# A change to a kernel

A Trainium2 kernel in raw Bass. Each change is traced through the code before it is run; then its result is given, and at the end why.

## The inputs

From the reference program:

~~~python
D_MODEL = 1024
BATCH = 1
SEQ = 1024
DEPTH = 1
DEC_BATCH = 8
DEC_SEQ = 4
PAST_LEN = 2048
PAGE_SIZE = 128
HEAD_DIM = 64
ATTN_HEADS = D_MODEL // HEAD_DIM
KV_HEADS = ATTN_HEADS // 4
GQA_GROUP = ATTN_HEADS // KV_HEADS
WINDOW = 128
N_BUCKETS = 32
MAX_DISTANCE = 128
RET_HEADS = 4
RET_DV = D_MODEL // RET_HEADS
RET_DK = RET_DV // 2
RET_CHUNK = 128
ROPE_BASE = 10000.0
IN_WIDTH = (ATTN_HEADS + 2 * KV_HEADS) * HEAD_DIM + RET_HEADS * (2 * RET_DK + 2 * RET_DV) + 2 * D_MODEL
N_GROUPS = 4
EXPERTS_PER_GROUP = 8
N_EXPERTS = N_GROUPS * EXPERTS_PER_GROUP
TOP_K = 2
EXPERT_FF = D_MODEL // 2
MOE_BLOCK = 128
NORM_EPS = 1e-6
NEG_INF = -1e30
kernel_name = 'hybrid_swa_sink_retention_hmoe_step'
_drawn_inputs = setup_inputs
def setup_inputs(seed: int = 0) -> dict:
    key = jax.random.key(seed)
    ks = jax.random.split(key, 24)
    def nrm(k, shape, scale):
        return jax.random.normal(k, shape, jnp.float32) * scale
    attn_w = ATTN_HEADS * HEAD_DIM
    ret_w = RET_HEADS * RET_DV
    return {
        'x_prompt': nrm(ks[0], (BATCH, SEQ, D_MODEL), 1.0),
        'x_sample': nrm(ks[1], (DEC_BATCH, DEC_SEQ, D_MODEL), 1.0),
        'cache_k': nrm(ks[2], (DEPTH, DEC_BATCH, WINDOW, KV_HEADS, HEAD_DIM), 1.0),
        'cache_v': nrm(ks[3], (DEPTH, DEC_BATCH, WINDOW, KV_HEADS, HEAD_DIM), 1.0),
        'state_ret': nrm(ks[4], (DEPTH, DEC_BATCH, RET_HEADS, RET_DK, RET_DV), 0.3),
        'norm_mix': 1.0 + nrm(ks[5], (DEPTH, D_MODEL), 0.02),
        'w_in': nrm(ks[6], (DEPTH, D_MODEL, IN_WIDTH), D_MODEL ** -0.5),
        'attn_sink': nrm(ks[7], (DEPTH, ATTN_HEADS), 0.5),
        'rel_bias': nrm(ks[8], (N_BUCKETS, ATTN_HEADS), 0.5),
        'w_branch_attn': nrm(ks[9], (DEPTH, attn_w, D_MODEL), attn_w ** -0.5),
        'w_branch_ret': nrm(ks[10], (DEPTH, ret_w, D_MODEL), ret_w ** -0.5),
        'w_out': nrm(ks[11], (DEPTH, D_MODEL, D_MODEL), D_MODEL ** -0.5),
        'norm_ffn': 1.0 + nrm(ks[12], (DEPTH, D_MODEL), 0.02),
        'w_router_group': nrm(ks[13], (DEPTH, D_MODEL, N_GROUPS), D_MODEL ** -0.5),
        'b_router_group': nrm(ks[14], (DEPTH, N_GROUPS), 0.01),
        'w_router_expert': nrm(ks[15], (DEPTH, D_MODEL, N_EXPERTS), D_MODEL ** -0.5),
        'b_router_expert': nrm(ks[16], (DEPTH, N_EXPERTS), 0.01),
        'w_gate': nrm(ks[17], (DEPTH, N_EXPERTS, D_MODEL, EXPERT_FF), D_MODEL ** -0.5),
        'w_up': nrm(ks[18], (DEPTH, N_EXPERTS, D_MODEL, EXPERT_FF), D_MODEL ** -0.5),
        'w_down': nrm(ks[19], (DEPTH, N_EXPERTS, EXPERT_FF, D_MODEL), EXPERT_FF ** -0.5),
        'norm_final': 1.0 + nrm(ks[20], (D_MODEL,), 0.02),
    }
def setup_inputs(seed=0):
    import zlib
    import numpy as np
    out = dict(_drawn_inputs(seed))
    spreads = {}
    factors = {'attn_sink': 8.0, 'b_router_expert': 4.257, 'norm_final': 2.948}
    for name, (base, spread) in spreads.items():
        noise = np.random.default_rng([zlib.crc32(name.encode()), seed]).standard_normal(out[name].shape)
        drawn = base * np.exp(spread * noise) if base else spread * noise
        out[name] = __import__('jax').numpy.asarray(drawn.astype(out[name].dtype))
    for name, factor in factors.items():
        out[name] = (out[name] * factor).astype(out[name].dtype)
    return out
~~~

## The kernel

This version passes the check below. Parts that the changes do not touch are left out, as marked.

~~~python
import math
from collections import namedtuple
from contextlib import ExitStack
import numpy as np
import concourse.bass as bass
from concourse import mybir
F32 = mybir.dt.float32
F32R = mybir.dt.float32r
I32 = mybir.dt.int32
U32 = mybir.dt.uint32
ACT = mybir.ActivationFunctionType
ALU = mybir.AluOpType
AX = mybir.AxisListType.X
ds = bass.ds
P = 128
D = 1024
KT = D // P
# ... lines 18 to 25 left out
KVH, GQA = 4, 4
# ... lines 27 to 35 left out
C_Q, C_K, C_V = 0, 1024, 1280
# ... lines 37 to 52 left out
def constants():
    c = {}
    c["ident"] = np.eye(P, dtype=np.float32)
# ... lines 56 to 62 left out
    c["skew_mask"] = np.broadcast_to(np.where(ok, 0.0, NEG), (HEADS, SKEW)).astype(np.float32).copy()
# ... lines 64 to 101 left out
    c["c_decay"] = np.broadcast_to(np.exp(P * lg).astype(np.float32), (P, RH)).copy()
    c["samp_c_decay"] = np.broadcast_to(np.exp(DL * lg).astype(np.float32), (P, RH)).copy()
    c["ones"] = np.ones((P, P), np.float32)
    c["before"] = (np.arange(P)[:, None] < np.arange(P)[None]).astype(np.float32)
    c["iota"] = np.broadcast_to(np.arange(P, dtype=np.float32), (P, P)).copy()
# ... lines 107 to 111 left out
    c["groups"] = np.broadcast_to((np.arange(NE) // EPG).astype(np.float32), (P, NE)).copy()
# ... lines 113 to 128 left out
def first_loads(sp, ch, stage):
    sources = {"kv": [ch.w_in[:, :, C_K + q * P:C_K + (q + 1) * P] for q in range(3)],
               "attention": (ch.w_in[:, :, 0:P], ch.w_in[:, :, P:2 * P]),
               "branch": (ch.w_in[:, :, C_GA:C_GA + P], ch.w_in[:, :, C_GRT:C_GRT + P], ch.w_attn[:, :, 0:P]),
               "retention": (ch.w_in[:, :, C_GR:C_GR + P], ch.w_in[:, :, C_GR + P:C_GR + 2 * P]),
               "merge": (ch.w_ret[:, :, 0:P], ch.w_ret[:, :, P:2 * P]),
               "out": [ch.w_out[:, :, q * P:(q + 1) * P] for q in range(3)]}[stage]
    for slot, src in enumerate(sources):
        sp.dma_start(ch.raw[:, slot], src).then_inc(ch.w_sems[stage][slot], 16)
# ... lines 138 to 149 left out
def stage_front(nc, ch):
    sem = ch.sem
    x_in, scale_done = [sem(f"n_x{s}") for s in range(3)], sem("n_scaled")
    gain_in, sq_done, ms_done, root_done, rstd_done = sem("n_gain"), sem("n_sq"), sem("n_ms"), sem("n_root"), sem("n_rstd")
    turned, hi_done, lo_done, ident_in = sem("n_turned"), sem("n_hi"), sem("n_lo"), sem("n_ident")
    w_in, w_hi, w_lo, kv_mm, k_out, v_out, zeroed = (
        ch.w_sems["kv"] + [sem("kv_w3")], sem("kv_hi"), sem("kv_lo"), sem("kv_mm"), sem("kv_kout"), sem("kv_vout"), sem("kv_zero"))
    tb = ch.tables
    bias_mm, bias_sum = tb.bias_mm, tb.bias_sum
    q_hi, q_lo, q_mm, q_out = sem("nq_hi"), sem("nq_lo"), sem("nq_mm"), sem("nq_out")
    kd_done, kt_turned, kt_done = sem("nk_kd"), sem("nk_turned"), sem("nk_out")
    XB = 3
    with ExitStack() as st:
        sb = ch.sbuf(st)
        flat = ch.attn[:].rearrange("p k t -> p (k t)")
        xb = flat[:, 0:XB * D].rearrange("p (s d) -> p s d", s=XB)
# ... lines 166 to 172 stand in the diff
        q_banks = lambda f: [banks[3 * f + g] for g in range(3)]
        wH, wL = sb("kv_wH", [P, KT, 4 * P], F32R), sb("kv_wL", [P, KT, 4 * P], F32R)
        banks = ch.banks
        kv_bank = lambda t: banks[4 + t % 2]
        bias_bank = lambda n: banks[6 + n % 2]
        with nc.Block() as block:
            @block.sync
            def _(sp):
                def load(t):
                    m, s = rows_of(t), t % XB
                    if t >= XB:
# ... lines 184 to 196 stand in the diff
                    if t == XB + 1:
                        sp.wait_ge(w_lo, 2)
                        first_loads(sp, ch, "attention")
                sp.dma_start(ch.sinkrow[:], ch.attn_sink_row.broadcast_to([P, HEADS])).then_inc(ch.sink_in, 16)
                sp.wait_ge(w_lo, 3)
                sp.wait_ge(ch.bias_out, 16)
                first_bias = ch.raw[:, 2].rearrange("p k n -> p (k n)").rearrange("p (g n) -> p g n", g=GQA)
                for a in range(P // COPIES):
# ... lines 205 to 207 left out
                for f in range(2):
                    sp.wait_ge(q_lo, f + 1)
                    sp.dma_start(ch.raw[:, f], ch.w_in[:, :, 2 * P + f * P:2 * P + (f + 1) * P]).then_inc(ch.w_sems["attention"][f], 16)
            @block.gpsimd
            def _(pool):
# ... lines 213 to 220 left out
                for c in range(KVH):
                    for i in range(DL):
                        for par in range(2):
                            dst = tb.relx[:, c, i, :].rearrange("w (b r f j) -> w b r f j", r=2, f=2, j=DL)[:, :, par, :, i]
                            src = tb.relb[:, c * GQA:(c + 1) * GQA].rearrange("w (f r) -> w r f", r=2)[:, par:par + 1, :]
                            pool.tensor_copy(dst, src.broadcast_to([BUCKETS, DB, 2])).then_inc(tb.relx_done, 1)
                for q, (lo, hi, at) in enumerate(((0, 4, 0), (4, 8, 0), (8, 9, 4))):
# ... lines 228 to 230 left out
                    pool.tensor_copy(ch.Kd[:, at:at + hi - lo], ch.K[:, lo:hi, 0:HD].rearrange("p n (o d) -> p n o d", o=1)
                                     .broadcast_to([P, hi - lo, 2, HD])).then_inc(kd_done, 1)
            @block.scalar
            def _(act):
                def front(t):
                    m, s = rows_of(t), t % 2
                    act.wait_ge(x_in[t % XB], 16 * (t // XB + 1))
# ... lines 238 to 252 stand in the diff
                        act.wait_ge(zeroed, 2)
# ... lines 254 to 268 stand in the diff
                    back(t)
                    if t == 1:
                        act.wait_ge(bias_sum, 1)
                        act.dma_start(ch.skew.rearrange("h (q u) -> h q u", u=SKEW),
                                      ch.skew_rows[:].rearrange("h (o u) -> h o u", o=1).broadcast_to([HEADS, COPIES, SKEW])).then_inc(ch.bias_out, 16)
                    if t >= 2:
                        evacuate(t - 2)
                def queries_hi(f):
                    act.wait_ge(ch.w_sems["attention"][f], 16)
                    act.wait_ge(scale_done, 7)
                    act.activation(qH[f][:], ch.raw[:, f], ACT.Copy).then_inc(q_hi, 1)
# ... lines 280 to 283 left out
                for f in range(2):
                    act.wait_ge(q_mm, f + 1)
                    for g in range(3):
                        ins = act.activation(ch.qT[:, 0, f, g * TG:(g + 1) * TG], q_banks(f)[g][:, 0:TG], ACT.Copy, scale=HD ** -0.5)
                    ins.then_inc(q_out, 1)
            @block.vector
            def _(dve):
                def front(t):
                    m, s = rows_of(t), t % 2
                    dve.wait_ge(sq_done, t + 1)
                    dve.tensor_scalar(stat[0:m, s, 1:2], stat[0:m, s, 0:1], 1.0 / D, EPS, ALU.mult, ALU.add).then_inc(ms_done, 1)
                    dve.wait_ge(root_done, t + 1)
                    dve.reciprocal(stat[0:m, s, 3:4], stat[0:m, s, 2:3]).then_inc(rstd_done, 1)
                    dve.wait_ge(rstd_done, t + 1)
                    if t >= 2:
# ... lines 299 to 335 stand in the diff
                    dve.wait_ge(q_hi, f + 1)
                    dve.wait_ge(sq_done, NT)
                    dve.tensor_tensor(qL[f][:], ch.raw[:, f], qH[f][:].bitcast(F32), ALU.subtract).then_inc(q_lo, 1)
                def keys(q):
                    dve.wait_ge(kt_turned, q + 1)
                    w = 4 * P if q < 2 else NS
                    dve.tensor_copy(ch.kT[:, q * 4 * P:q * 4 * P + w], banks[6 + q % 2][:, 0:w]).then_inc(kt_done, 1)
# ... lines 343 to 348 left out
            def _(pe):
                def turn(t):
                    m, s = rows_of(t), t % 2
                    pe.wait_ge(scale_done, t + 1)
                    if t >= 2:
                        pe.wait_ge(lo_done, t * 2 - 2)
                    for b in range(2):
                        for k in range(4):
                            tr = pe.transpose(banks[2 * s + b][:, k * P:k * P + m], xs[0:m, s, (4 * b + k) * P:(4 * b + k + 1) * P],
                                              ch.ident[0:m, 0:m])
                        tr.then_inc(turned, 1)
                def sampled_bias(c):
                    if c:
                        pe.wait_ge(bias_sum, c)
                    for i in range(DL):
                        mm = pe.matmul(bias_bank(c + 1)[:, 0:P + NS], tb.relx[:, c, i, :], tb.shot[:, i, :], start=(i == 0), stop=(i == DL - 1))
# ... lines 365 to 378 stand in the diff
                def turn_keys(q):
                    lo, hi, at = ((0, 4, 0), (4, 8, 0), (8, 9, 4))[q]
                    pe.wait_ge(kd_done, q + 1)
                    if q == 2:
                        pe.wait_ge(kt_done, 1)
                    for t in range(hi - lo):
                        tr = pe.transpose(banks[6 + q % 2][:, t * P:(t + 1) * P], ch.Kd[:, at + t].rearrange("p o d -> p (o d)"), ch.ident[:])
# ... lines 386 to 401 stand in the diff
                        sink.then_inc(bias_mm, 1)
                    if t + 2 < NT:
                        turn(t + 2)
                    if t == NB - 1:
                        pe.wait_ge(bias_sum, KVH + 2)
                        turn_keys(0)
                for f in range(2):
# ... lines 409 to 416 left out
def stage_attention(nc, ch):
    sem = ch.sem
    w_in, stored = ch.w_sems["attention"], sem("a_stored")
    bias_in, ck_in, cv_in = [ch.bias0_in, sem("a_bias1")], sem("a_ck"), sem("a_cv")
    kd_done, vd_done, kt_turned, kt_done = sem("a_kd"), sem("a_vd"), sem("a_ktt"), sem("a_kt")
    hi_done, lo_done, q_mm, q_out = sem("a_hi"), sem("a_lo"), sem("a_qmm"), sem("a_qout")
# ... lines 423 to 437 left out
    with ExitStack() as st:
        sb = ch.sbuf(st)
        raw = ch.raw
        over_wH = nc.alloc_sbuf_tensor_at("a_S_last", [P, GQA, 2 * P], F32, offset=nc.sbuf_base)
        wH, wL = sb("a_wH", [P, 2, KT, P], F32R), sb("a_wL", [P, 2, KT, P], F32R)
        out, qT, kT, Kd = ch.attn, ch.qT, ch.kT, ch.Kd
        Vd = sb("a_Vd", [NS, 2, HD])
        bias = [raw[:, 2].rearrange("p k n -> p (k n)").rearrange("p (g n) -> p g n", g=GQA), sb("a_bias_t", [P, GQA, 2 * P])[:]]
# ... lines 446 to 463 left out
        def cols_of(m):
            return slice(P, 2 * P) if m % NB == 0 else slice(0, 2 * P)
        with nc.Block() as block:
            @block.sync
            def _(sp):
                def weights(c, f):
                    sp.wait_ge(lo_done, (c - 2) * 2 + f + 1)
                    sp.dma_start(raw[:, f], ch.w_in[:, :, c * 256 + f * P:c * 256 + (f + 1) * P]).then_inc(w_in[f], 16)
# ... lines 472 to 490 left out
                for c in range(KVH):
                    cached_values(c)
                    if c + 2 < KVH:
                        weights(c + 2, 0)
                        weights(c + 2, 1)
# ... lines 496 to 503 left out
                sp.wait_ge(lo_done, 2 * (KVH - 1))
# ... lines 505 to 509 left out
            def _(pool):
                def keys(c, q):
# ... lines 512 to 515 left out
                    tiles = slice(q * 4, min(q * 4 + 4, NT))
                    n = tiles.stop - tiles.start
                    pool.tensor_copy(Kd[:, 0:n], ch.K[:, tiles, c * HD:(c + 1) * HD].rearrange("p n (o d) -> p n o d", o=1)
                                     .broadcast_to([P, n, 2, HD])).then_inc(kd_done, 1)
                def values(c):
                    if c:
                        pool.wait_ge(z_mm, c * Z_PER)
                    pool.tensor_copy(Vd[:], ch.V[0:NS, NB, c * HD:(c + 1) * HD].rearrange("p (o d) -> p o d", o=1)
                                     .broadcast_to([NS, 2, HD])).then_inc(vd_done, 1)
                def normalize(m):
                    pool.wait_ge(rcp_done, m + 1)
                    S, w = scores_of(m), cols_of(m)
                    pool.tensor_tensor(S[:, :, w], S[:, :, w], rcp[:, m % 3, :].rearrange("p (g o) -> p g o", o=1)
                                       .broadcast_to([P, GQA, w.stop - w.start]), ALU.mult).then_inc(p_norm, 1)
# ... lines 530 to 543 left out
            def _(act):
                def split_hi(c, f):
                    act.wait_ge(w_in[f], c * 16 + 16)
                    if c >= 2:
                        act.wait_ge(q_mm, projected(c - 2, (f + 1) * CK))
                    act.activation(wH[:, f], raw[:, f], ACT.Copy).then_inc(hi_done, 1)
                def queries(c, k):
                    act.wait_ge(q_mm, projected(c, k) + 1)
                    f, g = divmod(k, CK)
                    act.activation(qT[:, (c + 1) % 2, f, g * QG:(g + 1) * QG], q_bank(k)[:, 0:QG], ACT.Copy, scale=HD ** -0.5).then_inc(q_out, 1)
                def out_evac(m):
                    c, n = divmod(m, NB)
                    act.wait_ge(o_mm, m + 1)
                    act.activation(out[:, c * 2:c * 2 + 2, n * P:(n + 1) * P],
                                   banks[6][:, 0:2 * P].rearrange("p (f i) -> p f i", f=2), ACT.Copy).then_inc(o_out, 1)
# ... lines 559 to 566 left out
                def turned_copy(m):
                    act.wait_ge(p_turned, 2 * m + 1)
                    act.activation(PT[:, 0], banks[4][:].rearrange("p (g i) -> p g i", g=GQA), ACT.Copy).then_inc(pt_hi, 1)
                def sampled(c, step):
                    act.wait_ge(z_mm, c * Z_PER + step + 1)
                    if step < 2:
                        act.activation(cKT[:, 4 * step:4 * step + 4, :], b7[:].rearrange("p (b k) -> p b k", b=4), ACT.Copy).then_inc(z_out, 1)
                    if step == 3:
                        act.activation(ZT[:, 0, :], b7[:, 0:P], ACT.Copy)
                        act.activation(ZT[0:NS, 1, :], b7[0:NS, P:2 * P], ACT.Copy).then_inc(z_out, 1)
# ... lines 577 to 603 left out
            def _(dve):
                def split_lo(c, f):
                    dve.wait_ge(hi_done, (c - 1) * 2 + f + 1)
                    dve.tensor_tensor(wL[:, f], raw[:, f], wH[:, f].bitcast(F32), ALU.subtract).then_inc(lo_done, 1)
# ... lines 608 to 611 left out
                def front(m):
                    S, s, w, c = scores_of(m), m % 3, cols_of(m), m // NB
                    heads = slice(c * GQA, (c + 1) * GQA)
                    if m % NB == 0:
                        dve.wait_ge(bias_in[c % 2], (c // 2 + 1) * BIAS_IN)
                    dve.wait_ge(s_mm, m + 1)
                    if m >= 3:
                        dve.wait_ge(p_turned, 2 * (m - 2))
                    for h in range(2):
                        ins = dve.tensor_tensor(S[:, 2 * h:2 * h + 2, w], banks[h][:].rearrange("p (g k) -> p g k", g=2)[:, :, w],
                                                bias[c % 2].rearrange("p (f r) k -> p r f k", r=2)[:, h, :, w], ALU.add)
                    ins.then_inc(s_sum, 1)
                    dve.wait_ge(s_sum, m + 1)
                    dve.tensor_reduce(nm[:, s, :], S[:, :, w], AX, ALU.max, negate=True).then_inc(m_red, 1)
                    dve.wait_ge(m_red, m + 1)
                    dve.tensor_tensor(nm[:, s, :], nm[:, s, :], negsink[:, heads], ALU.min).then_inc(nm_done, 1)
                    dve.wait_ge(nm_done, m + 1)
                    dve.tensor_tensor(dd[:, s, :], nm[:, s, :], negsink[:, heads], ALU.subtract).then_inc(d_done, 1)
                def back(m):
                    s = m % 3
                    dve.wait_ge(p_exp, m + 1)
                    dve.wait_ge(sink_exp, m + 1)
                    dve.tensor_tensor(ninv[:, s, :], rs[:, s, :], es[:, s, :], ALU.add).then_inc(den_done, 1)
                    dve.wait_ge(den_done, m + 1)
                    dve.reciprocal(rcp[:, s, :], ninv[:, s, :]).then_inc(rcp_done, 1)
# ... lines 637 to 639 left out
                def sampled_queries(c):
# ... lines 641 to 645 left out
                    for par in range(2):
                        r = slice(par * HD, (par + 1) * HD)
# ... lines 648 to 650 left out
                def sampled_scores(c):
# ... lines 652 to 658 left out
                    dve.tensor_tensor(zs[:, 2:3], zs[:, 0:1], ch.negsink_rows[:, c:c + 1], ALU.subtract).then_inc(z_d, 1)
# ... lines 660 to 667 left out
                def sampled_out(c):
                    dve.wait_ge(z_mm, c * Z_PER + 5)
                    for par in range(2):
                        r = slice(par * HD, (par + 1) * HD)
# ... lines 672 to 679 left out
                front(0)
                split_lo(1, 0)
                front(1)
                back(0)
                for c in range(KVH):
                    for n in range(NB):
                        m = c * NB + n
                        if m + 2 < NBLK:
                            front(m + 2)
# ... lines 689 to 691 left out
                        if m + 1 < NBLK:
                            back(m + 1)
# ... lines 694 to 706 left out
            def _(pe):
                def turn_keys(c, q):
# ... lines 709 to 711 left out
                    tiles = range(q * 4, min(q * 4 + 4, NT))
                    for t in tiles:
                        at = t - q * 4
                        tr = pe.transpose(b7[:, at * P:(at + 1) * P], Kd[:, at].rearrange("p o d -> p (o d)"), ch.ident[:])
                    tr.then_inc(kt_turned, 1)
                def scores(m):
# ... lines 718 to 724 left out
                    keys = slice(max(b - 1, 0) * P, (b + 1) * P)
                    for g in range(GQA):
                        r = slice((g % 2) * HD, (g % 2 + 1) * HD)
# ... lines 728 to 739 left out
                def chunk(c, k):
# ... lines 741 to 743 left out
                    pe.wait_ge(lo_done, c * 2 + f + 1)
                    for kk in range(KT):
                        cols = slice(g * QG, (g + 1) * QG)
                        mm = split_matmuls(pe, q_bank(k)[:, 0:QG], (wH[:, f, kk, :], wL[:, f, kk, :]), (ch.xH[:, kk, cols], ch.xL[:, kk, cols]),
# ... lines 748 to 814 left out
        self.ch, self.h, self.kmask, self.vcopy, self.v, self.rot, self.S0, self.skdec, self.scdec = ch, h, kmask, vcopy, v, rot, S0, skdec, scdec
# ... lines 816 to 842 left out
def branch_programs(nc, ch):
    sem = ch.sem
    KINDS = 3
    w_in = ch.w_sems["branch"]
    hi_done, lo_done, mm_done = sem("b_hi"), sem("b_lo"), sem("b_mm")
    a_hi, a_lo = sem("b_ahi"), sem("b_alo")
    ga_out, gr_out, m1_out, gr_st, m1_st = sem("b_ga"), sem("b_gr"), sem("b_m1"), sem("b_grst"), ch.m1_st
    ch.b_mm, ch.b_gr, ch.b_m1, ch.b_gr_st = mm_done, gr_out, m1_out, gr_st
    with ExitStack() as st:
        sb = ch.sbuf(st)
        assert nc.sbuf_base == ch.attn_at
        ch.g_H, ch.g_L = (nc.alloc_sbuf_tensor_at(n, [P, 2, KT, P], F32R, offset=at) for n, at in (("r_gH", ch.m1_at - 16 * D), ("r_gL", ch.m1_at - 8 * D)))
        brL, brH = sb("brL", [P, KT, T], F32R), sb("brH", [P, KT, T], F32R)
        raw = ch.raw
        wH, wL = sb("b_wH", [P, KINDS, KT, P], F32R), sb("b_wL", [P, KINDS, KT, P], F32R)
# ... lines 858 to 870 left out
        def sync(sp):
            def load(m, q):
                src = (ch.w_in[:, :, ds(m * P + C_GA, P)], ch.w_in[:, :, ds(m * P + C_GRT, P)], ch.w_attn[:, :, ds(m * P, P)])[q]
                sp.dma_start(raw[:, q], src).then_inc(w_in[q], 16)
            with sp.Fori(1, KT) as m:
                for q in range(KINDS):
                    sp.wait_ge(lo_done, m * KINDS - KINDS + q + 1)
                    apart(sp, ch)
                    load(m, q)
            sp.wait_ge(lo_done, KT * KINDS)
# ... lines 881 to 889 left out
        def scalar(act):
            def split_hi(m, q):
                act.wait_ge(w_in[q], m * 16 + 16)
                act.activation(wH[:, q], raw[:, q], ACT.Copy).then_inc(hi_done, 1)
            split_hi(0, 0)
            split_hi(0, 1)
            for k in range(KT):
                act.activation(brH[:, k, :], ch.attn[:, k, :], ACT.Copy).then_inc(a_hi, 1)
# ... lines 898 to 911 left out
            for i in range(2):
                act.wait_ge(ch.w_sems["retention"][i], 16)
                act.activation(ch.g_H[:, i], raw[:, i], ACT.Copy).then_inc(ch.r_hi, 1)
        def vector(dve):
            def split_lo(m, q):
                dve.wait_ge(hi_done, m * KINDS + q + 1)
                dve.tensor_tensor(wL[:, q], raw[:, q], wH[:, q].bitcast(F32), ALU.subtract).then_inc(lo_done, 1)
            split_lo(0, 0)
            split_lo(0, 1)
            for k in range(KT):
                dve.wait_ge(a_hi, k + 1)
                dve.tensor_tensor(brL[:, k, :], ch.attn[:, k, :], brH[:, k, :].bitcast(F32), ALU.subtract).then_inc(a_lo, 1)
            split_lo(0, 2)
            def step(m, m2, last):
# ... lines 926 to 928 left out
                else:
                    for i in range(2):
                        dve.wait_ge(ch.r_hi, i + 1)
                        dve.tensor_tensor(ch.g_L[:, i], raw[:, i], ch.g_H[:, i].bitcast(F32), ALU.subtract).then_inc(ch.r_lo, 1)
# ... lines 933 to 942 left out
        def tensor(pe):
            with pe.Fori(0, KT // 2) as j:
                for m2 in range(2):
                    m = j * 2 + m2
                    for q, free in ((0, (gr_out, m)), (1, (m1_out, m)), (2, (ga_out, m + 1))):
                        pe.wait_ge(lo_done, m * KINDS + q + 1)
# ... lines 949 to 951 left out
                        t_layout_product(pe, bank_set(m2, q), (wH[:, q], wL[:, q]), (ch.xH, ch.xL) if q < 2 else (brH, brL)).then_inc(mm_done, 1)
        return Programs(sync, gpsimd, scalar, vector, tensor)
def retention_programs(nc, ch, ret):
    sem = ch.sem
    ORDER = [(C_GR, DV, 4), (C_GR + P, DV, 5), (C_QR, DK, 0), (C_KR, DK, 1), (C_VR, DV, 2), (C_VR + P, DV, 3)]
    PIECES = len(ORDER)
# ... lines 958 to 960 left out
    before = lambda h, k=0: DVT + len(CHUNKS) * h + k
    w_in = ch.w_sems["retention"]
    tab_in, hi_done, lo_done, g_mm, sg_done, g_done = sem("r_tab"), ch.r_hi, ch.r_lo, sem("r_gmm"), sem("r_sg"), sem("r_g")
# ... lines 964 to 970 left out
    with ExitStack() as st:
        sb = ch.sbuf(st)
        raw = ch.raw
        wH, wL = sb("r_wH", [P, KT, PIECES * P], F32R), sb("r_wL", [P, KT, PIECES * P], F32R)
# ... lines 975 to 986 left out
        ch.states_at = nc.sbuf_base
        S = sb("r_S", [P, DV])
# ... lines 989 to 1000 left out
        ch.r_done, ch.s0_new, ch.p_mm, ch.r_ready = r_done, s0_new, p_mm, (v_out, rot_a, t_out)
# ... lines 1002 to 1011 left out
        def sync(sp):
# ... lines 1013 to 1018 left out
            def load(h, p):
                c0, step, _ = ORDER[p % PIECES]
                sp.wait_ge(lo_done, h * PIECES + p - 1)
                apart(sp, ch)
                sp.dma_start(raw[:, p % 2], ch.w_in[:, :, ds((h + p // PIECES) * step + c0, P)]).then_inc(w_in[p % 2], 16)
# ... lines 1024 to 1028 left out
            sp.wait_ge(lo_done, RH * PIECES)
# ... lines 1030 to 1078 left out
        def scalar(act):
            def split_hi(h, p, count):
                slot = ORDER[p][2]
                act.wait_ge(w_in[p % 2], count)
                act.activation(wH[:, :, slot * P:(slot + 1) * P], raw[:, p % 2], ACT.Copy).then_inc(hi_done, 1)
            def sigmoid(bank, f, g):
                return act.activation(gs[:, f, g * TG:(g + 1) * TG], bank[:, 0:TG], ACT.Sigmoid)
            def body(h, last):
# ... lines 1087 to 1093 left out
                def evac_v(t):
# ... lines 1095 to 1106 left out
                    act.activation(v[0:m, t % 3], banks[t % 2][0:m, 2 * P:4 * P], ACT.Copy).then_inc(v_out, 1)
                evac_v(0)
                evac_v(1)
                for t in range(NT):
                    m = rows_of(t)
                    act.wait_ge(turned, h * NT + t + 1)
                    act.activation(qkT[:, :, 0:m], banks[2][:, 0:3 * P].rearrange("p (a i) -> p a i", a=3)[:, :, 0:m], ACT.Copy).then_inc(t_out, 1)
# ... lines 1114 to 1136 left out
                    act.activation(rstd[:, 0:m], rstd[:, 0:m], ACT.Sqrt).then_inc(root_done, 1)
# ... lines 1138 to 1146 left out
        def vector(dve):
            def split_lo(h, p):
# ... lines 1149 to 1151 left out
                dve.tensor_tensor(wL[:, :, cols], raw[:, p % 2], wH[:, :, cols].bitcast(F32), ALU.subtract).then_inc(lo_done, 1)
# ... lines 1153 to 1155 left out
            def body(h, last):
# ... lines 1157 to 1187 left out
                for t in range(NT):
# ... lines 1189 to 1236 left out
                    dve.tensor_tensor(ret[:, ds(h * DVT, DVT), t * P:t * P + m], og[:, :, 0:m],
                                      rstd[:, 0:m].rearrange("p (o i) -> p o i", o=1).broadcast_to([P, DVT, m]), ALU.mult).then_inc(r_done, 1)
# ... lines 1239 to 1247 left out
        def tensor(pe):
            def body(h, last):
                def gate_chunk(k):
# ... lines 1251 to 1256 left out
                    pe.wait_ge(lo_done, (h + 1) * PIECES + f + 1)
# ... lines 1258 to 1262 left out
                def project(t, ks):
                    m = rows_of(t)
                    if ks[0] == 0:
                        if t < 2:
                            pe.wait_ge(g_done, before(h) - 1 + t)
                        else:
                            pe.wait_ge(v_out, h * NT + t - 1)
                            pe.wait_ge(rot_a, h * NT + t - 1)
                    for k in ks:
                        mm = split_matmuls(pe, banks[t % 2][0:m, :], (ch.xH[:, k, t * P:t * P + m], ch.xL[:, k, t * P:t * P + m]),
                                           (wH[:, k, 0:4 * P], wL[:, k, 0:4 * P]), k == 0, k == KT - 1)
                    if ks[-1] == KT - 1:
                        mm.then_inc(p_mm, 1)
# ... lines 1276 to 1282 left out
                pe.wait_ge(lo_done, h * PIECES + PIECES)
# ... lines 1284 to 1351 left out
            for f in range(DVT):
                pe.wait_ge(lo_done, f + 1)
# ... lines 1354 to 1358 left out
def merge_programs(nc, ch, ret):
    sem = ch.sem
    w_in, hi_done, lo_done, mm_done = ch.w_sems["merge"], sem("m_hi"), sem("m_lo"), sem("m_mm")
    r_hi, r_lo, g_in, m_in, g_mul, sum_done, mh_done, ml_done = (
        sem("m_rhi"), sem("m_rlo"), [sem("m_g0"), sem("m_g1")], [sem("m_m0"), sem("m_m1")], sem("m_gmul"), sem("m_sum"), sem("m_mh"), sem("m_ml"))
    with ExitStack() as st:
        sb = ch.sbuf(st)
        assert nc.sbuf_base == ch.ret_at
        rL, rH = sb("m_rL", [P, KT, T], F32R), sb("m_rH", [P, KT, T], F32R)
        raw = ch.raw
        wH, wL = sb("m_wH", [P, 2, KT, P], F32R), sb("m_wL", [P, 2, KT, P], F32R)
# ... lines 1370 to 1373 left out
        def rows_hi(act, k):
            act.wait_ge(ch.r_done, RH * NT if k // 2 == RH - 1 else (RH - 1) * NT)
            act.activation(rH[:, k, :], ret[:, k, :], ACT.Copy).then_inc(r_hi, 1)
        def rows_lo(dve, k):
            dve.wait_ge(r_hi, k + 1)
            dve.tensor_tensor(rL[:, k, :], ret[:, k, :], rH[:, k, :].bitcast(F32), ALU.subtract).then_inc(r_lo, 1)
        def early_scalar(act):
            act.wait_ge(w_in[0], 16)
            act.wait_ge(ch.p_mm, RH * NT)
            act.activation(wH[:, 0], raw[:, 0], ACT.Copy).then_inc(hi_done, 1)
            for k in range(EARLY_HI):
                rows_hi(act, k)
        def early_vector(dve):
            dve.wait_ge(hi_done, 1)
            dve.tensor_tensor(wL[:, 0], raw[:, 0], wH[:, 0].bitcast(F32), ALU.subtract).then_inc(lo_done, 1)
            for k in range(EARLY_LO):
                rows_lo(dve, k)
        ch.merge_early = Early(early_scalar, early_vector)
# ... lines 1392 to 1395 left out
        def sync(sp):
            with sp.Fori(1, KT // 2) as j:
                for s in range(2):
                    m = j * 2 + s
                    sp.wait_ge(lo_done, m - 1)
                    apart(sp, ch)
                    sp.dma_start(raw[:, s], ch.w_ret[:, :, ds(m * P, P)]).then_inc(w_in[s], 16)
# ... lines 1403 to 1408 left out
            sp.wait_ge(lo_done, KT)
# ... lines 1410 to 1423 left out
        def scalar(act):
            def step(j, s, last):
                m = j * 2 + s
                if not last:
                    act.wait_ge(w_in[s], j * 16 + 32)
                    act.wait_ge(mm_done, m + 1)
                    act.activation(wH[:, s], raw[:, s], ACT.Copy).then_inc(hi_done, 1)
                act.wait_ge(sum_done, m + 1)
                act.activation(ch.xH[:, ds(m, 1), :], gate[:, s:s + 1], ACT.Copy).then_inc(mh_done, 1)
            for k in range(EARLY_HI, KT):
                rows_hi(act, k)
            act.wait_ge(w_in[1], 16)
            act.activation(wH[:, 1], raw[:, 1], ACT.Copy).then_inc(hi_done, 1)
            walk(act, step)
        def vector(dve):
            def split_lo(s, count):
                dve.wait_ge(hi_done, count)
                dve.tensor_tensor(wL[:, s], raw[:, s], wH[:, s].bitcast(F32), ALU.subtract).then_inc(lo_done, 1)
            def step(j, s, last):
# ... lines 1443 to 1455 left out
                dve.tensor_tensor(ch.xL[:, ds(m, 1), :], gate[:, s:s + 1], ch.xH[:, ds(m, 1), :].bitcast(F32), ALU.subtract).then_inc(ml_done, 1)
# ... lines 1457 to 1462 left out
        def tensor(pe):
            def product(s, m, ready=None):
                pe.wait_ge(lo_done, m + 1)
                t_layout_product(pe, banks[3 * s:3 * s + 3], (wH[:, s], wL[:, s]), (rH, rL), ready).then_inc(mm_done, 1)
# ... lines 1467 to 1482 left out
def output_programs(nc, ch):
    sem = ch.sem
    w_in, hi_done, lo_done, mm_done, x_in = ch.w_sems["out"], sem("o_hi"), sem("o_lo"), sem("o_mm"), [sem("o_x0"), sem("o_x1")]
# ... lines 1486 to 1495 left out
    with ExitStack() as st:
        sb = ch.sbuf(st)
        raw = lambda q: ch.raw[:, q] if q < 3 else ch.more[:, q - 3]
        wH, wL = sb("o_wH", [P, KT, D], F32R), sb("o_wL", [P, KT, D], F32R)
        xin, x2, xn = sb("o_xin", [P, 2, D]), sb("o_x2s", [P, 2, D]), sb("o_xns", [P, 2, D])
        junk, gain = sb("o_junk", [P, D]), sb("o_gain", [P, D])
        stat, root1 = sb("o_stat", [P, 2, 4]), sb("o_root1", [1, 1])
# ... lines 1503 to 1512 left out
        iota, groups, before, ones = over("t_iota", [P, P]), over("t_groups", [P, NE]), over("t_before", [P, P]), over("t_ones", [P, P])
# ... lines 1514 to 1526 left out
        def sync(sp):
            for t in range(NT):
# ... lines 1529 to 1533 left out
                if t == 1:
                    sp.wait_ge(lo_done, KT)
# ... lines 1536 to 1580 left out
        def scalar(act):
            for q in range(KT):
                act.wait_ge(w_in[q], 16)
                act.activation(wH[:, :, q * P:(q + 1) * P], raw(q), ACT.Copy).then_inc(hi_done, 1)
            def front(t):
                m, s = rows_of(t), t % 2
                act.wait_ge(add_done, t + 1)
                act.activation(junk[0:m], x2[0:m, s], ACT.Square, accum_out=stat[0:m, s, 0:1]).then_inc(sq_done, 1)
                act.wait_ge(ms_done, t + 1)
                act.activation(stat[0:m, s, 2:3], stat[0:m, s, 1:2], ACT.Sqrt).then_inc(root_done, 1)
            def back(t):
                m = rows_of(t)
                act.wait_ge(turned, t * 2 + 1)
                act.wait_ge(r_mm, t)
                act.activation(xT[:, 0:4, 0:m], banks[4][:].rearrange("p (k i) -> p k i", k=4)[:, :, 0:m], ACT.Copy).then_inc(t_out0, 1)
# ... lines 1596 to 1615 left out
        def vector(dve):
# ... lines 1617 to 1632 left out
            def front(t):
                m, s = rows_of(t), t % 2
                dve.wait_ge(mm_done, t + 1)
                dve.wait_ge(x_in[s], 16 * (t // 2 + 1))
                if t >= 2:
                    dve.wait_ge(x2_st[s], 16 * (t // 2))
                    dve.wait_ge(sq_done, t - 1)
                for f in range(NH):
                    cols = slice(f * 512, (f + 1) * 512)
                    ins = dve.tensor_tensor(x2[0:m, s, cols], banks[2 * s + f][0:m, :], xin[0:m, s, cols], ALU.add)
                ins.then_inc(add_done, 1)
# ... lines 1644 to 1656 left out
            def back(t):
                m = rows_of(t)
                dve.wait_ge(turned, t * 2 + 2)
                dve.wait_ge(r_mm, t)
                dve.tensor_copy(xT[:, 4:8, 0:m], banks[5][:].rearrange("p (k i) -> p k i", k=4)[:, :, 0:m]).then_inc(t_out1, 1)
# ... lines 1662 to 1707 left out
            def weights(t):
                m = rows_of(t)
                dve.wait_ge(e_done, 2 * t + 2)
                done(dve.reciprocal(den[0:m, 2:3], den[0:m, 0:1]))
                done(dve.tensor_scalar(den[0:m, 3:4], den[0:m, 1:2], 1.0, None, ALU.add))
                done(dve.reciprocal(den[0:m, 3:4], den[0:m, 3:4]))
                done(dve.tensor_tensor(ch.gates[0:m, t, 0:1], den[0:m, 2:3], den[0:m, 3:4], ALU.mult))
                done(dve.tensor_tensor(ch.gates[0:m, t, 1:2], ch.gates[0:m, t, 0:1], den[0:m, 1:2], ALU.mult))
# ... lines 1716 to 1770 left out
        def tensor(pe):
            def project(t, f, half=None):
                m, s = rows_of(t), t % 2
                if t >= 2 and f == 0:
                    pe.wait_ge(add_done, t - 1)
                if t == 0:
                    pe.wait_ge(lo_done, (f + 1) * KT // NH)
                for k in range(KT) if half is None else range(half * KT // 2, (half + 1) * KT // 2):
                    rows, cols = slice(t * P, t * P + m), slice(f * 512, (f + 1) * 512)
                    mm = split_matmuls(pe, banks[2 * s + f][0:m, :], (ch.xH[:, k, rows], ch.xL[:, k, rows]),
                                       (wH[:, k, cols], wL[:, k, cols]), k == 0, k == KT - 1)
                if f == NH - 1 and half == 1:
                    mm.then_inc(mm_done, 1)
# ... lines 1784 to 1858 left out
def expert_chunk(sp, ch, kind, e, q, into=None):
# ... lines 1860 to 1876 left out
        self.ch, self.served = ch, served
# ... lines 1878 to 1889 left out
        ch = self.ch
# ... lines 1891 to 1901 left out
        ch, idx, rows = self.ch, self.idx, self.rows
# ... lines 1903 to 1947 left out
        ch, banks, rows, xT, h, hT = self.ch, self.ch.banks, self.rows, self.xT, self.h, self.hT
# ... lines 1949 to 1972 left out
class Combine:
# ... lines 1974 to 1978 left out
        self.ch, self.gain, self.served = ch, gain, served
# ... lines 1980 to 1985 left out
        self.junk, self.stat = sb("c_junk", [P, D]), sb("c_stat", [P, NT, 5])
    def place_diag(self, sb):
        self.diag = sb("c_diag", [P, len(self.ON_PE), 2, P])
    def halves(self, t):
        return [self.ch.banks[b] for b in self.ON_PE[t]]
    def sync(self, sp):
        ch = self.ch
# ... lines 1993 to 2034 left out
    def vector(self, dve):
        Y, x2, stat, gates, gain = self.Y, self.ch.x2_tiles, self.stat, self.ch.gates, self.gain
# ... lines 2037 to 2075 left out
    def tensor(self, pe):
        Y, x2, ident = self.Y, self.ch.x2_tiles, self.ch.ident
# ... lines 2078 to 2097 left out
def stage_experts(nc, ch, output, x2_at):
    sem = ch.sem
    w_in = ch.e_w_in
    w_hi, w_lo, used = ch.e_w_hi, ch.e_w_lo, {kind: sem(f"e_use{kind}") for kind in "gud"}
# ... lines 2102 to 2105 left out
    with ExitStack() as st:
        sb = ch.sbuf(st)
        raw, H, L = ch.e_raw, ch.e_H, ch.e_L
# ... lines 2109 to 2123 left out
        XT, G, U, HT, Y = banks[0:2], banks[2], banks[3], banks[4], banks[5:7]
# ... lines 2125 to 2347 left out
def hybrid_decoder_layer(nc, ins, outs, consts):
    ch = Chip()
    ch.c = consts
    k_tiles = lambda w: w.rearrange("o (k p) n -> p (o k) n", p=P)
    ch.x_prompt = ins["x_prompt"].rearrange("b t d -> (b t) d")
    ch.x_sample = ins["x_sample"].rearrange("b t d -> (b t) d")
    ch.cache_k, ch.cache_v = (ins[n].rearrange("o b w h d -> (o b) w (h d)") for n in ("cache_k", "cache_v"))
    ch.state_ret = ins["state_ret"].rearrange("o b h d e -> (o b) h d e")
    ch.norm_mix, ch.norm_ffn = ins["norm_mix"], ins["norm_ffn"]
    ch.norm_final = ins["norm_final"].rearrange("(o d) -> o d", o=1)
    ch.w_in, ch.w_attn, ch.w_ret, ch.w_out = (k_tiles(ins[n]) for n in ("w_in", "w_branch_attn", "w_branch_ret", "w_out"))
    ch.w_rg, ch.w_re = (ins[n].rearrange("o (p k) n -> p (o k) n", p=P) for n in ("w_router_group", "w_router_expert"))
    ch.b_rg, ch.b_re = ins["b_router_group"], ins["b_router_expert"]
    ch.attn_sink, ch.attn_sink_row = ins["attn_sink"].rearrange("o h -> h o"), ins["attn_sink"]
    ch.rel_bias = ins["rel_bias"]
    ch.w_gate, ch.w_up, ch.w_down = (ins[n].rearrange("o e a b -> (o e) a b") for n in ("w_gate", "w_up", "w_down"))
    ch.y_prompt = outs["y_prompt"].rearrange("b t d -> (b t) d")
    ch.y_sample = outs["y_sample"].rearrange("b t d -> (b t) d")
    ch.new_k_prompt, ch.new_v_prompt = (outs[n].rearrange("o b w h d -> (o b w) (h d)") for n in ("new_k_prompt", "new_v_prompt"))
    ch.new_k_sample, ch.new_v_sample = (outs[n].rearrange("o b w h d -> (o b) w (h d)") for n in ("new_k_sample", "new_v_sample"))
    ch.new_state_prompt = outs["new_state_prompt"].rearrange("o b h d e -> (o b h) d e")
    ch.new_state_sample = outs["new_state_sample"].rearrange("o b h d e -> (o b) h d e")
    skew = nc.dram_tensor("skew", [HEADS, COPIES * SKEW], F32).ap()
    ch.skew = skew
    ch.skew_read = [bass.AP(skew.tensor, P - 1 - a * COPIES, [[SKEW - 1, COPIES], [COPIES * SKEW, HEADS], [1, 2 * P]]) for a in range(P // COPIES)]
    ch.gate_t = nc.dram_tensor("gate_t", [P, KT, T], F32).ap()
    ch.m1_t = nc.dram_tensor("m1_t", [P, KT, T], F32).ap()
    ch.x2_d = nc.dram_tensor("x2_d", [T, D], F32).ap()
    ch.xn2_d = nc.dram_tensor("xn2_d", [T, D], F32).ap()
    ch.toktab = nc.dram_tensor("toktab", [SLOTS, 2], I32).ap()
    ch.y_d = nc.dram_tensor("y_d", [2 * T, D], F32).ap()
    with ExitStack() as top:
        ch.sbuf = lambda st: (lambda name, shape, dt=F32: st.enter_context(nc.sbuf_tensor(name, shape, dt)))
        sb = ch.sbuf(top)
        ch.passed = nc.alloc_semaphore(name="passed")
# ... lines 2383 to 2386 left out
        ch.sem = mixer_sem
        ch.banks = [top.enter_context(nc.psum_tensor(f"bank{i}", [P, 512], F32)) for i in range(8)]
        ch.ident = sb("identity", [P, P])
        ch.tokens, ch.slots2, ch.gates = sb("tokens", [P, NT, 2, 2], I32), sb("slots2", [P, NT, 2], I32), sb("gates", [P, NT, 2])
        ch.beyond = sb("beyond", [1, 1 + MAXOVER], I32)
        rows_at = nc.sbuf_top - 4 * D
        ch.m1_at = nc.sbuf_top - 4 * T
        ch.idx_at = rows_at - 4 * 2 * IDX
        ch.more_at = ch.idx_at - 4 * (KT - 3) * D
        x2_at = ch.idx_at - 4 * NT * D
        ch.experts_at = -(-nc.sbuf_base // 32) * 32
        with ExitStack() as xs:
            sb = ch.sbuf(xs)
            ch.xH, ch.xL = sb("xH", [P, KT, T], F32R), sb("xL", [P, KT, T], F32R)
            ch.raw = sb("raw", [P, 3, KT, P])
# ... lines 2402 to 2407 left out
            ch.w_sems["out"] = [nc.alloc_semaphore(name=f"w_out{slot}") for slot in range(KT)]
# ... lines 2409 to 2464 left out
        ch.x2_tiles, ch.x2_in = nc.alloc_sbuf_tensor_at("x2_tiles", [P, NT, D], F32, offset=x2_at), ch.sem("c_x")
# ... lines 2466 to 2487 left out
~~~

## The check

Each version is built for the chip and then run in the instruction-level simulator with its race detector on. The run must end, and the outputs must be finite and agree with the reference within bounds. A version can fail by a data race, a semaphore race, a deadlock, NaN or inf, wrong values, a read of memory that it has not written, or a refusal by the build. The simulator fills memory that was never written with NaN and refuses most reads of bytes that still belong to an earlier tile.

## Change 1, to the kernel above

~~~diff
--- before.py
+++ after.py
@@ -166,7 +166,9 @@
         xs = flat[:, 3 * D:5 * D].rearrange("p (s d) -> p s d", s=2)
         junk, gain = flat[:, 5 * D:6 * D], flat[:, 6 * D:7 * D]
         raw3 = flat[:, 7 * D:8 * D].rearrange("p (k n) -> p k n", k=KT)
-        raw = lambda q: ch.raw[:, q] if q < 3 else raw3
+        pieces = lambda ap: ap.rearrange("p k n -> p (k n)").rearrange("p (a n) -> p a n", a=2)
+        raw = lambda q: pieces(ch.raw[:, q] if q < 3 else raw3)
+        tiles = lambda q: slice(2 * q, 2 * q + 2)
         stat = sb("n_stat", [P, 2, 4])
         over = lambda name, slot: nc.alloc_sbuf_tensor_at(name, [P, KT, P], F32R, offset=ch.attn_at + 4 * slot * D)
         qH, qL = [over("nq_H0", 0), over("nq_H1", 7)], [over("nq_L0", 1), over("nq_L1", 5)]
@@ -184,13 +186,12 @@
                         sp.wait_ge(scale_done, t - XB + 1)
                     sp.dma_start(xb[0:m, s, :], ch.x_sample if t == NB else ch.x_prompt[t * P:(t + 1) * P, :]).then_inc(x_in[s], 16)
                 def weights(q):
-                    sp.dma_start(raw(q), ch.w_in[:, :, C_K + q * P:C_K + (q + 1) * P]).then_inc(w_in[q], 16)
+                    sp.dma_start(raw(q), ch.w_in[:, tiles(q), C_K:C_K + 4 * P]).then_inc(w_in[q], 16)
                 load(0)
-                weights(0)
-                weights(1)
+                sp.dma_start(gain, ch.norm_mix.broadcast_to([P, D])).then_inc(gain_in, 16)
+                for q in range(4):
+                    weights(q)
                 load(1)
-                weights(2)
-                weights(3)
                 load(2)
                 for t in range(XB, NT):
                     load(t)
@@ -238,15 +239,15 @@
                     act.activation(junk[0:m, :], xb[0:m, t % XB, :], ACT.Square, accum_out=stat[0:m, s, 0:1]).then_inc(sq_done, 1)
                     act.wait_ge(ms_done, t + 1)
                     act.activation(stat[0:m, s, 2:3], stat[0:m, s, 1:2], ACT.Sqrt).then_inc(root_done, 1)
-                def back(t):
+                def back(t, halves=(0, 1)):
                     m, s = rows_of(t), t % 2
-                    for b in range(2):
+                    for b in halves:
                         act.wait_ge(turned, t * 2 + b + 1)
                         act.activation(ch.xH[:, 4 * b:4 * b + 4, t * P:t * P + m],
                                        banks[2 * s + b][:].rearrange("p (k m) -> p k m", m=P)[:, :, 0:m], ACT.Copy).then_inc(hi_done, 1)
                 def weights_hi(q):
                     act.wait_ge(w_in[q], 16)
-                    act.activation(wH[:, :, q * P:(q + 1) * P], raw(q), ACT.Copy).then_inc(w_hi, 1)
+                    act.activation(wH[:, tiles(q)], raw(q), ACT.Copy).then_inc(w_hi, 1)
                 def evacuate(t):
                     m = rows_of(t)
                     if t == NB:
@@ -254,15 +255,17 @@
                     act.wait_ge(kv_mm, t + 1)
                     act.activation(ch.K[0:m, t, :], kv_bank(t)[0:m, 0:2 * P], ACT.Copy).then_inc(k_out, 1)
                     act.activation(ch.V[0:m, t, :], kv_bank(t)[0:m, 2 * P:4 * P], ACT.Copy).then_inc(v_out, 1)
-                act.dma_start(gain, ch.norm_mix.broadcast_to([P, D])).then_inc(gain_in, 16)
                 act.dma_start(ch.ident[:], ch.c["ident"]).then_inc(ident_in, 16)
+                act.wait_ge(ident_in, 16)
+                act.activation(junk[0:1, 0:1], ch.ident[0:1, 0:1], ACT.Sqrt)
                 front(0)
                 weights_hi(0)
+                back(0, (0,))
                 weights_hi(1)
-                front(1)
-                back(0)
+                back(0, (1,))
                 weights_hi(2)
                 weights_hi(3)
+                front(1)
                 for t in range(1, NT):
                     if t + 1 < NT:
                         front(t + 1)
@@ -299,37 +302,37 @@
                         dve.wait_ge(turned, t * 2 - 2)
                     dve.scalar_tensor_tensor(out=xs[0:m, s, :], in0=xb[0:m, t % XB, :], scalar=stat[0:m, s, 3:4], in1=gain[0:m, :],
                                              op0=ALU.mult, op1=ALU.mult).then_inc(scale_done, 1)
-                def back(t):
+                def back(t, halves=(0, 1)):
                     m, s = rows_of(t), t % 2
                     cols = slice(t * P, t * P + m)
-                    for b in range(2):
+                    for b in halves:
                         dve.wait_ge(hi_done, t * 2 + b + 1)
                         dve.tensor_tensor(ch.xL[:, 4 * b:4 * b + 4, cols],
                                           banks[2 * s + b][:].rearrange("p (k m) -> p k m", m=P)[:, :, 0:m],
                                           ch.xH[:, 4 * b:4 * b + 4, cols].bitcast(F32), ALU.subtract).then_inc(lo_done, 1)
                 def weights_lo(q):
                     dve.wait_ge(w_hi, q + 1)
-                    dve.tensor_tensor(wL[:, :, q * P:(q + 1) * P], raw(q), wH[:, :, q * P:(q + 1) * P].bitcast(F32),
-                                      ALU.subtract).then_inc(w_lo, 1)
+                    dve.tensor_tensor(wL[:, tiles(q)], raw(q), wH[:, tiles(q)].bitcast(F32), ALU.subtract).then_inc(w_lo, 1)
                 dve.wait_ge(gain_in, 16)
                 front(0)
                 weights_lo(0)
+                back(0, (0,))
                 weights_lo(1)
-                front(1)
-                back(0)
+                back(0, (1,))
                 weights_lo(2)
                 weights_lo(3)
+                front(1)
                 dve.wait_ge(bias_mm, 1)
                 dve.tensor_tensor(ch.skew_rows[:], bias_bank(0)[0:HEADS, 0:SKEW], tb.mask[:], ALU.add).then_inc(bias_sum, 1)
                 for t in range(1, NT):
                     if t + 1 < NT:
                         front(t + 1)
                     back(t)
-                    if t <= KVH:
-                        c = t - 1
+                    if 2 <= t <= KVH + 1:
+                        c = t - 2
                         dve.wait_ge(bias_mm, c + 2)
                         dve.tensor_tensor(ch.sampbias[:, c, :], bias_bank(c + 1)[:, 0:P + NS], tb.smask[:], ALU.add).then_inc(bias_sum, 1)
-                    if t == KVH + 1:
+                    if t == KVH + 2:
                         dve.wait_ge(bias_mm, KVH + 2)
                         dve.tensor_scalar(ch.negsink_rows[:], bias_bank(KVH + 1)[:, 0:KVH], -1.0, None, ALU.mult).then_inc(bias_sum, 1)
                 def queries_lo(f):
@@ -365,14 +368,16 @@
                     mm.then_inc(bias_mm, 1)
                 def project(t):
                     m = rows_of(t)
-                    pe.wait_ge(lo_done, t * 2 + 2)
-                    if t == 0:
-                        pe.wait_ge(w_lo, 4)
+                    if t:
+                        pe.wait_ge(lo_done, t * 2 + 2)
                     if t >= 2:
                         pe.wait_ge(k_out, t - 1)
                         pe.wait_ge(v_out, t - 1)
                     cols = slice(t * P, t * P + m)
                     for k in range(KT):
+                        if t == 0 and k % 2 == 0:
+                            pe.wait_ge(lo_done, 1 + k // 4)
+                            pe.wait_ge(w_lo, 1 + k // 2)
                         mm = split_matmuls(pe, kv_bank(t)[0:m, :], (ch.xH[:, k, cols], ch.xL[:, k, cols]),
                                            (wH[:, k, :], wL[:, k, :]), k == 0, k == KT - 1)
                     mm.then_inc(kv_mm, 1)
@@ -386,16 +391,18 @@
                     tr.then_inc(kt_turned, 1)
                 pe.wait_ge(ident_in, 16)
                 turn(0)
+                project(0)
                 turn(1)
                 pe.wait_ge(tb.tab_in, 16 * 7)
                 pe.matmul(bias_bank(0)[0:HEADS, 0:SKEW], tb.relb[:], tb.hot[:], start=True, stop=True).then_inc(bias_mm, 1)
                 for t in range(NT):
-                    project(t)
-                    if t < KVH:
-                        if t == 0:
+                    if t:
+                        project(t)
+                    if 1 <= t <= KVH:
+                        if t == 1:
                             pe.wait_ge(tb.relx_done, KVH * DL * 2)
-                        sampled_bias(t)
-                    if t == KVH:
+                        sampled_bias(t - 1)
+                    if t == KVH + 1:
                         pe.wait_ge(bias_sum, KVH)
                         for c in range(KVH):
                             sink = pe.matmul(bias_bank(KVH + 1)[:, c:c + 1], tb.sinkhot[:, c, :], tb.sinkcol[:], start=True, stop=True)
~~~

### Trace

1. Hunks in the diff's order.
 - Views: `pieces` regroups a raw slot as [P, 2, 512]; `tiles(q)` is k-tiles 2q and 2q+1.
 - SP: `gain` now loads from SP. Weight piece q is two k-tiles by 512 columns. Order: load(0), gain, four weights, load(1), load(2).
 - ACT: `back` takes `halves`; `weights_hi` writes `wH[:, tiles(q)]`; a one-element Sqrt goes into `junk`; front(1) moves after weights_hi(3).
 - DVE: the same split and reorder. The sampled bias sums move one trip later (t 2..5), the sink rows to t = 6.
 - PE: project(0) goes before turn(1), with staged waits. sampled_bias moves to t 1..4, the sink matmuls to t = 5.

2. Shapes. A raw slot is [P, 8, 128], so 1024 elements, regrouped as (2, 512). The source `ch.w_in[:, tiles(q), C_K:C_K + 4 * P]` is [P, 2, 512], and `wH[:, tiles(q)]` of [P, 8, 512] is [P, 2, 512]. All three agree. For q = 3, `raw3` is slot 7 of flat, tiles 6 and 7. The four pieces cover tiles 0..7 and columns C_K..C_K+511, which is K then V (1024, 1280). `project` reads `wH[:, k, :]`, the same meaning as before. The SBUF views step only along the free dimension, so the partition still comes from dim 0.

3. Are the raw slots refilled too early? `first_loads(sp, ch, "attention")` fills slots 0 and 1 after `w_lo >= 2`. w_lo 1 and 2 are weights_lo(0) and (1), each behind w_hi of the same q, so both readers are past. Slot 2 waits on w_lo 3. `nq_H1` lies on slot 7, raw3's bytes; queries_hi waits scale_done 7, which DVE posts long after weights_lo(3). The "kv" entry of `first_loads` keeps the old layout. No printed line calls it; the printed `weights(q)` performs these loads and `act.wait_ge(w_in[q], 16)` counts one load each.

4. Gain. One DMA still increments gain_in by 16, and DVE waits 16 before front(0). SP issues it with no wait in front that depends on DVE: load(0) has none, since t < XB. The bytes (slot 6) have no other writer in the printed lines of `stage_front`.

5. The new Sqrt. It reads `ch.ident[0:1, 0:1]` after `act.wait_ge(ident_in, 16)`, so the value is loaded (1.0). ACT issued that DMA itself just before, so the wait can be met. It writes junk[0:1,0:1] and carries no increment. Next on ACT is front(0): wait x_in, then Square writes junk[0:m]. Is this write after write a race? No wait between them confirms that the first one finished. The Trainium skill's activation pages have SBUF outputs from this engine, and its engine notes call the ACT queue strict FIFO; its same-engine warning concerns a read of a fresh result. Nothing reads junk, and both writes are from ACT in queue order. That is a write-write pair on one in-order engine; it stays a small risk with the detector rather than a shown fault. Later, `nq_L1` on slot 5 waits `sq_done, NT`, after every junk write in queue order.

6. The first tile's chain.
 - ACT: front(0), weights_hi(0) → w_hi 1, back half 0 needs turned 1 → hi_done 1, weights_hi(1), back half 1 needs turned 2 → hi_done 2, weights_hi(2), (3), front(1).
 - DVE: front(0) → scale_done 1, w_lo 1, lo_done 1, w_lo 2, lo_done 2, w_lo 3, 4, front(1).
 - PE: turn(0) needs scale_done 1 and posts turned 1, 2. No wait leads back: each DVE wait is on an ACT item earlier in the same sequence, on DVE's own reciprocal or on the gain load.

7. project(0) by k. k = 0: lo_done 1, w_lo 1. k = 2: lo_done 1, w_lo 2. k = 4: lo_done 2, w_lo 3. k = 6: lo_done 2, w_lo 4. Tiles 0..3 of xL come with lo_done 1 (`4 * b:4 * b + 4`), 4..7 with lo_done 2; w_lo 1 + k//2 covers the pair holding k. Odd k uses the same pair and half. xH and wH are covered through hi_done and w_hi, which DVE awaited first. Accumulation runs in bank 4 alone, with start only at k = 0.

8. Does PE blocking in project(0) delay something it needs? It needs w_lo 4, which waits w_hi 4, which waits w_in[3], with the other three w_in and turned 2 ahead of it on ACT. ACT front(1) gives sq_done 2, DVE ms_done 2, ACT root_done 2, DVE scale_done 2. Closed without a cycle.

9. After that PE does the bias matmul (bias_mm 1). DVE waits for it after front(1) and posts bias_sum 1. PE loop t = 0: only turn(2), waiting lo_done 2 (banks 0, 1 drained by ACT and DVE) and scale_done 3. DVE t = 1: front(2) needs turned 2, giving scale_done 3. ACT t = 1: front(2), back(1) on turned 3, 4, then the skew store on bias_sum 1, already posted.

10. Middle trips. PE t = 1: project(1) on lo_done 4 in bank 5, then sampled_bias(0) in bank 7, unused before; bias_mm 2. turn(3) needs scale_done 4, from DVE t = 2 front(3), whose wait is turned 4. DVE t = 2 then back(2) (turn(2) done) and bias_mm 2 → bias_sum 2. PE t = 2: project(2) needs k_out 1, from ACT evacuate(0) at t = 2, which needs back(2) first: turned 6, available. sampled_bias(1) in bank 6 waits bias_sum 1, the read of bank 6's old contents.

11. Bias banks onward. sampled_bias(2), PE t = 3, bank 7: waits bias_sum 2, the c = 0 read. sampled_bias(3), t = 4, bank 6: bias_sum 3, the c = 1 read. The sink at t = 5, bank 7: bias_sum 4, the c = 2 read. bias_mm reaches 5 at t = 4 and 6 at t = 5. DVE: c = 3 at t = 5 waits 5; t = 6 waits 6 and posts bias_sum 6. Back(6) at DVE t = 6 needs turn(6), issued at PE t = 4; front(7) needs turned 12, turn(5), PE t = 3. No cycle.

12. Last trips. PE t = 7 waits `bias_sum, KVH + 2` = 6, posted at DVE t = 6, then turn_keys(0) writes bank 6, whose last reader was c = 3 (bias_sum 5). turn_keys(1) and (2) keep their order behind it. NT = 9 leaves t = 8 with 32 rows, with unchanged waits.

13. Shared statistics. stat slot 1 is first used by front(1). front(2) rewrites slot 0 column 0 after ACT has seen ms_done 1, DVE's read; column 2 is rewritten after ms_done 3, posted after DVE's earlier reciprocal and its rstd wait. x_in per slot counts are unchanged.

14. Weighing: every moved wait has its producer earlier, and shapes and values agree. The riskiest new access in data terms is project(0) reading half-built wL and xL, closed by `pe.wait_ge(w_lo, 1 + k // 2)` with `pe.wait_ge(lo_done, 1 + k // 4)`. The remaining doubt is the unwaited junk rewrite on ACT. The forecast is a pass.

Verdict before the run: it passes the check (chance of passing: 85 in 100).

### Result

The version failed with a data race.

~~~text
RaceCondition: Single-core race (core 0)
WRITE(attn) without proper synchronization with prior op WRITE(attn) which is Activation instruction #2, but this WRITE is only synchronized with Activation instructions through #0.
Prior Instruction I-149 : ACT Activation wait:S[n_ident]>=16 out=[dt.float32@attn_set+5120:[[8448, 1], [1, 1]]] in=[dt.float32@identity_set:[[128, 1], [1, 1]], 0, 1, 0] func=ActivationFunctionType.Sqrt 
Current Instruction I-151 : ACT Activation wait:S[n_x0]>=16 out=[dt.float32@attn_set+5120:[[8448, 128], [1, 1024]], dt.float32@n_stat_set:[[8, 128], [1, 1]]] in=[dt.float32@attn_set:[[8448, 128], [1, 1024]], 0, 1, 0] func=ActivationFunctionType.Square  update:S[n_sq]++1
~~~

## Trying a fix

Step 5 found this write pair. I-149 is the added Sqrt into `junk` (attn+5120); I-151 is front(0)'s Square over it. I-149 is Activation #2, but I-151's wait on n_x0 leaves it synchronized with Activation only through #0, so queue order was not accepted as completion.

~~~diff
--- before.py
+++ after.py
@@ -258,5 +258,5 @@
                 act.dma_start(ch.ident[:], ch.c["ident"]).then_inc(ident_in, 16)
                 act.wait_ge(ident_in, 16)
-                act.activation(junk[0:1, 0:1], ch.ident[0:1, 0:1], ACT.Sqrt)
+                act.activation(stat[0:1, 0, 2:3], ch.ident[0:1, 0:1], ACT.Sqrt)
                 front(0)
                 weights_hi(0)
~~~

The early Sqrt now writes `stat[0:1, 0, 2:3]`. Its next writer is front(0)'s Sqrt, behind ms_done 1, which DVE posts after sq_done 1 from the Square queued later than the early Sqrt. DVE reads that column only after root_done 1. The Square's accumulator goes to column 0, so no bytes overlap. No count or space changes. The remaining risk is a fault of the reordered first tile that this early stop hid. Chance of passing: 88 in 100.

The patched version passed the check.

The pass confirms that the clash in `junk` was the fault and that the check finds no second one behind it; the patched version was not run on a chip. The patch cures the fault: the early Sqrt's output has a later writer only behind the `sq_done` to `ms_done` round trip. It adds no wait and gives up no part of the change. A [1, 1] tile of its own would also do, for a little space.

## Why change 1 failed

Under this check, two overlapping SBUF writes by ACT need a semaphore chain that covers the first or an explicit drain between them; their order in the queue is not enough. The race message shows this for the pair. It does not hold for every engine: the matmuls of `sampled_bias` write one PSUM bank in turn with no semaphore between them, and the patched version passes.

Before the change only the Squares wrote `junk`, and they are chained: Square t posts `sq_done`, DVE waits for it and posts `ms_done`, and ACT waits for `ms_done` before the next Square. The added Sqrt stands before the first such round trip.

A chip would not be harmed by this pair, as far as the printed code shows (not run): no printed line reads `junk`, and `nq_L1`, which takes over the bytes, is written after `dve.wait_ge(sq_done, NT)`. Either landing order leaves the outputs alike.

The trace in hindsight. Step 5 found the exact pair, asked the right question and then closed it wrongly. It granted that "No wait between them confirms that the first one finished", then relied on "strict FIFO" for ACT. A strict FIFO gives the order of issue, not proof that the earlier write has landed: the Trainium skill's page on ScalarE records that back-to-back ACTIVATEs overlap by about 93 ns. The remark that the warning concerns only a fresh read took the lack of a warning for permission. "Nothing reads junk" bears on harm to values, not on whether the detector objects.

The printed code showed the need: the older writers of `junk` are separated by a semaphore round trip, while the new line has no increment, so no later wait could count it directly, and the wait on `x_in` counts a DMA.

Step 14 named the doubt again but ranked it below a pass. The semaphore and bank counts in steps 7 to 12 hold on recount.

To carry over. When a dummy or table-warming instruction is added on ACT, check that no later instruction, on the same engine or another, reads or writes its output bytes without a semaphore chain covering the dummy or, on the same engine, an explicit drain between them; under this checker, queue order alone does not order two overlapping SBUF writes by ACT.
